# A change to a kernel

A Trainium2 kernel in Tile. Each change is traced through the code before it is run; then its result is given, and at the end why.

## The inputs

From the reference program:

~~~python
D_MODEL = 1024
BATCH = 1
SEQ = 256
DEPTH = 2
DEC_BATCH = 1
DEC_SEQ = 32
PAST_LEN = 128
CHUNK = 64
N_META = 16
QBLOCK = 128
MLA_HEADS = 4
MLA_Q_LORA = 256
MLA_KV_LORA = 128
MLA_NOPE = 64
MLA_ROPE = 32
MLA_V = 64
ROPE_THETA = 10000.0
SB_HEADS = 4
SB_DH = 64
DIFF_HEADS = 4
DIFF_DQK = 32
DIFF_DV = 64
DSA_HEADS = 4
DSA_DH = 64
IDX_HEADS = 8
IDX_DIM = 32
DSA_TOPK = 256
N_BRANCH = 4
BR_W = 256
D_FF = 4 * D_MODEL
T5_BUCKETS = 32
T5_MAX_DIST = 128
LN_EPS = 1e-5
RMS_EPS = 1e-6
NEG_INF = -1e30
DN_ALPHA = (2 * DEPTH) ** 0.25
DN_BETA = (8 * DEPTH) ** -0.25
IN_SIZES = (MLA_Q_LORA, MLA_KV_LORA, MLA_ROPE,
            SB_HEADS * SB_DH, SB_HEADS * SB_DH, SB_HEADS * SB_DH,
            DIFF_HEADS * 2 * DIFF_DQK, DIFF_HEADS * 2 * DIFF_DQK, DIFF_HEADS * DIFF_DV,
            DSA_HEADS * DSA_DH, DSA_HEADS * DSA_DH, DSA_HEADS * DSA_DH,
            IDX_HEADS * IDX_DIM, IDX_DIM, IDX_HEADS,
            N_BRANCH * D_MODEL)
D_IN = int(sum(IN_SIZES))
~~~

The reference program's inputs, by name, type and shape:

~~~text
x_prompt: float32 [1, 256, 1024]
x_sample: float32 [1, 32, 1024]
cache_mla_kv: float32 [2, 1, 128, 128]
cache_mla_pe: float32 [2, 1, 128, 32]
cache_sb_k: float32 [2, 1, 128, 4, 64]
cache_sb_v: float32 [2, 1, 128, 4, 64]
cache_diff_k: float32 [2, 1, 128, 4, 2, 32]
cache_diff_v: float32 [2, 1, 128, 4, 64]
cache_dsa_k: float32 [2, 1, 128, 4, 64]
cache_dsa_v: float32 [2, 1, 128, 4, 64]
cache_dsa_kidx: float32 [2, 1, 128, 32]
meta: float32 [16, 1024]
ln_in_g: float32 [1024]
ln_in_b: float32 [1024]
w_in: float32 [2, 1024, 7112]
mla_qnorm_g: float32 [2, 256]
mla_w_uq: float32 [2, 256, 384]
mla_kvnorm_g: float32 [2, 128]
mla_w_uk: float32 [2, 128, 4, 64]
mla_w_uv: float32 [2, 128, 4, 64]
diff_lambda: float32 [2, 4, 32]
diff_subln_g: float32 [2, 64]
rel_bias: float32 [32, 8]
w_br: float32 [2, 4, 256, 1024]
w_out: float32 [2, 1024, 1024]
ln1_g: float32 [2, 1024]
ln1_b: float32 [2, 1024]
w_ff1: float32 [2, 1024, 4096]
b_ff1: float32 [2, 4096]
w_ff2: float32 [2, 4096, 1024]
b_ff2: float32 [2, 1024]
ln2_g: float32 [2, 1024]
ln2_b: float32 [2, 1024]
~~~

## The kernel

This version passes the check below. Parts that the changes do not touch are left out, as marked.

~~~python
import math
from contextlib import ExitStack
import numpy as np
import concourse.bass as bass
import concourse.tile as tile
from concourse import mybir
from concourse._compat import with_exitstack
F32 = mybir.dt.float32
F32R = mybir.dt.float32r
BF16 = mybir.dt.bfloat16
AF = mybir.ActivationFunctionType
OP = mybir.AluOpType
AX = mybir.AxisListType
PSUM = bass.MemoryType.PSUM
L = 2
D = 1024
KT = 8
NM, NP, NS, NPAST = 16, 256, 32, 128
TP = NM + NP
T = TP + NS
KW = TP + NPAST + NS
ALPHA = (2 * L) ** 0.25
RMS_EPS, LN_EPS = 1e-6, 1e-5
NEG = -1e30
TOPK_P, TOPK_S = 64, (NPAST + NS) // 4
RL = 335
RP = RL + 64
CG = [(16 + 64 * c, 80 + 64 * c) for c in range(4)]
PLACE = [0, 1, 3, 2]
C_ID, C_DUP64, C_DUP32, C_BLK, C_CS, C_SEL = 0, 128, 256, 384, 512, 512
C_N = C_CS + 304
P_LN = 16
P_QN, P_KVN, P_SUB, P_L1G, P_L1B, P_F1B, P_F2B, P_L2G, P_L2B, P_N = 0, 2, 3, 4, 12, 20, 52, 60, 68, 76
BLK = {}
# ... lines 35 to 38 left out
NCH = sum(v[1] for v in BLK.values())
OUTS = {'y': (D, T), 'ckv': (L, 128, T), 'kpe': (L, 32, T), 'sbk': (L, 256, T), 'sbv': (L, T, 256),
        'dfk': (L, 256, T), 'dfv': (L, T, 256), 'dsk': (L, 256, T), 'dsv': (L, T, 256), 'ki': (L, 32, T)}
@with_exitstack
def trunk(ctx: ExitStack, tc, I, O):
    nc = tc.nc
    PE, ACT, DVE, POOL, SP = nc.tensor, nc.scalar, nc.vector, nc.gpsimd, nc.sync
    ep = lambda *a, **k: ctx.enter_context(tc.tile_pool(*a, **k))
# ... lines 47 to 52 left out
    def bank2(name):
        return ps.tile([128, 2, 512], F32, name=name, tag="at", bufs=2)
    def bank(name):
        return ps.tile([128, 512], F32, name=name, tag="mm", bufs=4)
    def a_tile(shape, name, dt=F32):
        return sb.tile(shape, dt, name=name, tag="a", bufs=8)
    def g_tile(shape, name, dt=F32):
        return sb.tile(shape, dt, name=name, tag="g", bufs=8)
    def o_tile(shape, name, dt=F32):
        return sb.tile(shape, dt, name=name, tag="o", bufs=4)
    def e_tile(shape, name, dt=F32):
        return sb.tile(shape, dt, name=name, tag="e", bufs=7)
    def s_tile(shape, name):
        return sb.tile(shape, F32, name=name, tag="s", bufs=12)
    def behind(inst, first):
        if first is not None:
            tc.add_manual_dep(inst.ins, first.ins.name, mybir.DependencyInfo(
                mybir.DependencyClass.NoSync, mybir.DependencyReason.DATA), reason="issue order")
        return inst
    vec = cst.tile([128, P_LN + L * P_N], F32, name="vec")
    con = cst.tile([128, C_N], F32, name="con")
# ... lines 74 to 78 left out
    CS = con[:, C_CS:C_CS + T]
    ones = cst.tile([128, 128], F32, name="ones")
    trir = cst.tile([128, 128], F32R, name="trir")
    DVE.memset(ones, 1.0 / D)
    nones = cst.tile([128, 128], F32R, name="nones")
    DVE.tensor_scalar(nones, ones, -1.0 * D, None, op0=OP.mult)
    negb = cst.tile([128, 512], BF16, name="negb")
    identb = cst.tile([128, 128], BF16, name="identb")
    dupb = cst.tile([128, 128], BF16, name="dupb")
    xh = cst.tile([128, KT, T + 2], F32R, name="xh")
    xl = cst.tile([128, KT, T + 2], F32R, name="xl")
    PT0 = cst.tile([128, 4, TP], F32, name="PT0")
    PT1 = cst.tile([128, 4, 192], F32, name="PT1")
    PT2 = cst.tile([128, 4, 96], F32, name="PT2")
    PTP = cst.tile([128, 4, 32], F32, name="PTP")
    dscr = dr.tile([2, 2, 128, RP + 1], F32, name="dscr")
    bias_c = [[cst.tile([128, 2, w], F32, name=f"bc{b}{c}") for c, (_, w) in enumerate(CG)] for b in range(2)]
    bias_s = [cst.tile([128, NPAST + NS], F32, name=f"bs{b}") for b in range(2)]
    bias_m = [cst.tile([128, NM], F32, name=f"bm{b}") for b in range(2)]
    tabs = {}
    def table(b):
        tab = tabs[b] = g_tile([128, 2, RL], "tab")
        p = bank2("tabp")
        for j in range(2):
            for half in range(2):
                h = 4 * b + PLACE[2 * j + half]
                PE.matmul(p[64 * half:64 * half + 64, j, :RL], rb[:, RL + h:RL + h + 1].to_broadcast([32, 64]),
                          rb[:, 0:RL], start=True, stop=True)
        DVE.tensor_copy(tab, p[:, :, :RL])
    def setup_lane():
        yield
        SP.dma_start(con, I['con'])
        yield
        negf, tri = e_tile([128, 512], "negf"), e_tile([128, 128], "tri")
        SP.dma_start(tri, I['tri'])
        SP.dma_start(negf, I['neg'])
# ... lines 115 to 118 left out
        for b in (1, 0):
# ... lines 120 to 126 left out
            for c in (3, 2, 1, 0):
                q0, w = CG[c]
                SP.dma_start(bias_c[b][c], bass.AP(tensor=dscr.tensor, offset=base + 64 + 271 - q0,
                                                   ap=[[RP, 128], [128 * (RP + 1), 2], [1, w]]))
            for t, w, k in ((bias_s[b], NPAST + NS, 271 - NPAST), (bias_m[b], NM, 271)):
                for j in range(2):
                    SP.dma_start(t[64 * j:64 * j + 64], bass.AP(
# ... lines 134 to 138 left out
        def __init__(self, l, name, i, mm, after=None, now=False, pre=None, mid=None, lo=DVE, hold=0, lag=1, one=None):
            self.l, self.c, self.mm, self.after, self.pre, self.mid = l, BLK[name][0] + i, mm, after, pre, mid
            self.lo, self.hold, self.lag, self.one, self.n = lo, hold, 0 if now else lag, one, 0
    def load(st):
        st.raw = wp.tile([128, 1024], F32, name="raw", tag="raw", bufs=4)
        SP.dma_start(st.raw, I['w'][st.l, st.c])
    def split(st):
        st.hi = wp.tile([128, 1024], F32R, name="whi", tag="whi", bufs=3)
        exp, last = Norm.chain
        Norm.chain = (None, None)
        behind(ACT.activation(st.hi, st.raw, AF.Copy), exp)
        st.lo_t = wp.tile([128, 1024], F32R, name="wlo", tag="wlo", bufs=3)
        behind(st.lo.tensor_tensor(st.lo_t, st.raw, st.hi.bitcast(F32), OP.subtract), last if st.lo is DVE else None)
    def mm3(out, st, wcol, mh, ml, start, stop):
        PE.matmul(out, st.hi[:, wcol], mh, start=start, stop=False)
        PE.matmul(out, st.hi[:, wcol], ml, start=False, stop=False)
        PE.matmul(out, st.lo_t[:, wcol], mh, start=False, stop=stop)
    def rsqrt(v, n, out=None):
        y = out if out is not None else e_tile([128, T], "y")[:, :n]
        ACT.activation(y, v, AF.Ln)
        rsqrt.exp = ACT.activation(y, y, AF.Exp, scale=-0.5)
        DVE.scalar_tensor_tensor(v, v, -0.5, y, op0=OP.mult, op1=OP.mult)
        DVE.tensor_tensor(v, v, y, OP.mult)
        rsqrt.last = DVE.scalar_tensor_tensor(y, v, 1.5, y, op0=OP.add, op1=OP.mult)
        return y
    class Norm:
        chain = (None, None)
        def __init__(self, r, c0, g, b):
            self.r, self.c0, self.g, self.b = r, c0, g, b
            t = g_tile([128, 2, T], "nsum")
            self.s = [t[:, i] for i in range(2)]
        def rk(self, kt):
            return self.r[kt // 4][:, kt % 4, self.c0:T]
        def part(self, kt, eng, operand=True):
            if operand:
                self.operand_of(kt)
            self.sums(kt, eng, eng)
        def operand_of(self, kt):
            c0, g, r = self.c0, vec[:, self.g + kt:self.g + kt + 1], self.rk(kt)
            if kt == 0:
                for a, sign in ((0, -1.0), (1, 1.0)):
                    gb, h = vec[:, self.g + 8 * a:self.g + 8 * a + 8], xh[:, :, T + a]
                    ACT.activation(h, gb, AF.Copy, scale=sign)
                    DVE.scalar_tensor_tensor(xl[:, :, T + a], gb, sign, h.bitcast(F32), op0=OP.mult, op1=OP.subtract)
            ACT.activation(xh[:, kt, c0:T], r, AF.Copy, scale=g)
            DVE.scalar_tensor_tensor(xl[:, kt, c0:T], r, g, xh[:, kt, c0:T].bitcast(F32),
                                     op0=OP.mult, op1=OP.subtract)
        def sums(self, kt, e2, e1):
            r = self.rk(kt)
            s1, s2 = (s[:, self.c0:] for s in self.s)
            if kt == 0:
                ACT.activation(s2, r, AF.Square)
                e1.tensor_copy(s1, r)
            else:
                sq = e_tile([128, T], "sq")[:, self.c0:]
                ACT.activation(sq, r, AF.Square)
                Norm.last_sum = e1.tensor_tensor(s1, s1, r, OP.add)
                e2.tensor_tensor(s2, s2, sq, OP.add)
        def sums_early(self, kt):
            r, s1 = self.rk(kt), self.s[0]
            if kt == 0:
                self.sq, self.p = [], bank2("st")
            sq = self.s[1] if kt == 4 else e_tile([128, T], "sq")
            ACT.activation(sq, r, AF.Square)
            self.sq.append(sq)
# ... lines 204 to 209 left out
        def square_sum(self, kt):
            PE.matmul(self.p[:, 1, :T], ones, self.sq[kt], start=kt == 0, stop=kt == 4, skip_group_check=True)
        def stats(self):
# ... lines 213 to 216 left out
            else:
                p = bank2("st")
                for i in range(2):
                    PE.matmul(p[:, i, c0:T], ones, self.s[i][:, c0:], start=True, stop=True)
            self.mu, self.rs = (s[:, c0:] for s in self.s)
            v, mm = (e_tile([128, T], k)[:, c0:] for k in ("v", "mm"))
            ACT.activation(mm, p[:, 0, c0:T], AF.Square)
            ACT.activation(self.mu, p[:, 0, c0:T], AF.Copy)
# ... lines 225 to 228 left out
        def center(self, kt, eng):
            i = eng.tensor_tensor(self.rk(kt), self.rk(kt), self.mu, OP.subtract)
            if eng is DVE:
                behind(i, self.last_u)
            return i
        def scale(self, kt, eng):
            eng.tensor_tensor(self.rk(kt), self.rk(kt), self.rs, OP.mult)
        def gain(self, kt):
            DVE.scalar_tensor_tensor(self.rk(kt), self.rk(kt), vec[:, self.g + kt:self.g + kt + 1], self.rs,
                                     op0=OP.mult, op1=OP.mult)
        def operand(self, kt):
            b, h = vec[:, self.b + kt:self.b + kt + 1], xh[:, kt, self.c0:T]
            ACT.activation(h, self.rk(kt), AF.Identity, bias=b)
            DVE.scalar_tensor_tensor(xl[:, kt, self.c0:T], self.rk(kt), b, h.bitcast(F32),
                                     op0=OP.add, op1=OP.subtract)
        def fold(self, p, a, scale=1.0, bias=None):
            c0 = self.c0
            gb = s_tile([128, 2], "gb")
            if bias is None:
                DVE.tensor_scalar(gb[:, 1:2], p[:, T + 1:T + 2], scale, None, op0=OP.mult)
            else:
                DVE.tensor_tensor(gb[:, 1:2], p[:, T + 1:T + 2], bias, OP.add)
            u = e_tile([128, T], "u")
            self.last_u = behind(DVE.scalar_tensor_tensor(u[:, a:], self.mu[:, a - c0:], p[:, T:T + 1], p[:, a:T],
                                                          op0=OP.mult, op1=OP.add), self.last)
            return u, gb[:, 1:2]
    norm = [None]
    def layer(l):
# ... lines 257 to 260 left out
        R = {}
        done = set()
        lock = [None]
        def add(*a, **k):
            steps.append(Step(l, *a, **k))
            return steps[-1]
        def feat(name, i, after, width, fold=False, **k):
            box = {}
            def one(st, kt, k):
                if st.n == 0:
                    box['p'] = bank("fp")
                w = slice(c0 if width == 'q' else 0, T + 2 if fold else T)
                PE.matmul(box['p'][:, w], (st.lo_t if k == 2 else st.hi)[:, 128 * kt:128 * kt + 128],
                          (xl if k == 1 else xh)[:, kt, w], start=st.n == 0, stop=st.n == 3 * KT - 1)
                st.n += 1
            def mm(st, half):
                for kt in range(4 * half, 4 * half + 4):
                    for k in range(3):
                        one(st, kt, k)
            k['one'] = one
            return add(name, i, mm, lambda st: after(box['p']), **k)
        def q_after(dst, scale, nrm):
            def after(p):
                if nrm is None:
                    ACT.activation(dst()[:, c0:T], p[:, c0:T], AF.Copy, scale=scale)
                else:
                    u, b = nrm.fold(p, c0, scale)
                    DVE.tensor_tensor(u[:, c0:], u[:, c0:], nrm.rs[:, c0 - nrm.c0:], OP.mult)
                    ACT.activation(dst()[:, c0:T], u[:, c0:], AF.Identity, scale=scale, bias=b)
            return after
        def k_after(t, j, out_name, past):
            def after(p):
                k = t()
                ACT.activation(k[:, j, 0:TP], p[:, 0:TP], AF.Copy)
                DVE.tensor_copy(k[:, j, TP + NPAST:KW], p[:, TP:T])
                o = O[out_name][l].rearrange("(j p) t -> p j t", p=128)
                SP.dma_start(o[:, j, 0:TP], k[:, j, 0:TP])
                SP.dma_start(o[:, j, TP:T], k[:, j, TP + NPAST:KW])
            return after
        def v_steps(blk, key, **kw):
            def after(i):
                def f(p):
                    t = R[key, i] = sb.tile([128, T], F32, name="vf", tag="vf", bufs=1)
                    ACT.activation(t, p[:, 0:T], AF.Copy)
                    done.add((key, i))
                return f
            for i in range(2):
                feat(blk, i, after(i), 'k', **kw)
# ... lines 309 to 329 left out
        GROUPS = [3, 2, 1, 0, 's'] + (['m'] if l == 0 else [])
        hr = lambda h: slice(64 * (h % 2), 64 * (h % 2) + 64)
        def scores(g, qf, kf, sel=None):
            p = bank2("sc")
            if g in ('s', 'm'):
                q0, k0, w = (TP, TP, NPAST + NS) if g == 's' else (0, 0, NM)
                for h in range(4):
                    o = 32 * PLACE[h]
                    PE.matmul(p[o:o + 32, 0, :w], qf(h, slice(q0, q0 + 32)), kf(h, slice(k0, k0 + w)),
                              start=True, stop=True)
                return p[:, 0:1, :w], w
            q0, w = CG[g]
            if sel is not None:
                r = slice(64 * (g % 2), 64 * (g % 2) + 64)
                for j in range(2):
                    PE.matmul(p[:, j, :w], dupb[r], sel[r, :w], start=True, stop=False, skip_group_check=True)
            for h in range(4):
                j, o = h // 2, 64 * (PLACE[h] % 2)
                PE.matmul(p[o:o + 64, j, :w], qf(h, slice(q0, q0 + 64)), kf(h, slice(0, w)),
                          start=sel is None, stop=True, skip_group_check=True)
            return p[:, :, :w], w
        def softmax(src, n, w):
            mx = s_tile([128, 2], "mx")
            DVE.tensor_reduce(mx[:, :n], src, axis=AX.X, op=OP.max, negate=True)
            sm = s_tile([128, 2], "sm")
            e = e_tile([128, 2, w], "e")
            for j in range(n):
                ACT.activation(e[:, j], src[:, j], AF.Exp, bias=mx[:, j:j + 1], accum_out=sm[:, j:j + 1])
            rc = s_tile([128, 2], "rc")
            DVE.reciprocal(rc[:, :n], sm[:, :n])
            for j in range(n):
                DVE.tensor_scalar(e[:, j], e[:, j], rc[:, j:j + 1], None, op0=OP.mult)
            return e
        def put_pt(g, e, w):
            p = bank("tp")
            def turn(c, j, k0, kn):
                off = 0 if kn > 64 or k0 == 0 else 64
                PE.transpose(p[0:off + kn, c:c + 128], e[:, j, k0 - off:k0 + kn], ident)
                return p[off:off + kn]
# ... lines 369 to 373 left out
            if g == 'm':
                PE.matmul(p[0:16, 0:128], e[:, 0, 0:16], ident, start=True, stop=True)
                DVE.tensor_copy(PT0[0:16, :, 0:16], p[0:16, 0:128].rearrange("k (h q) -> k h q", h=4)[:, :, 0:16])
                return
            q0 = CG[g][0]
            tiles = [(PT0, 0, 0, min(w, 128))]
            if w > 128:
# ... lines 381 to 383 left out
            for t in (tiles[:2], tiles[2:]):
                if t and t[0][0] is PT2:
                    yield
                    p = bank("tp")
                rows = [[turn(256 * i + 128 * j, j, k0, kn) for j in range(2)][0]
                        for i, (_, _, k0, kn) in enumerate(t)]
                for i, (pt, qoff, k0, kn) in enumerate(t):
                    dst = pt[0:kn, :, q0 - qoff:q0 - qoff + 64]
                    src = rows[i][:, 256 * i:256 * i + 256].rearrange("k (h q) -> k h q", h=4)
                    if i == 0:
                        ACT.activation(dst, src, AF.Copy)
                    else:
                        DVE.tensor_copy(dst, src)
        def pipeline(units, front, lag=2):
            q = []
            for u in units:
                q.append(front(u))
                if len(q) > lag:
                    a = q.pop(0)
                    if a:
                        yield from put_pt(*a)
                yield
            for a in q:
                if a:
                    yield from put_pt(*a)
                yield
        def av_pt(vt):
            return lambda h: [(vt[:, 0, 64 * h:64 * h + 64], PT0[:, PLACE[h], c0:TP], c0, TP),
                              (vt[:, 1, 64 * h:64 * h + 64], PT1[:, PLACE[h]], 80, TP),
                              (vt[:, 2, 64 * h:64 * h + 64], PT2[:, PLACE[h]], 208, T),
                              (vt[:, 3, 64 * h:64 * h + 64], PTP[:, PLACE[h]], TP, T)]
        def av_pair(p, j, terms):
            tt = [terms(2 * j), terms(2 * j + 1)]
            n = len(tt[0])
            for i in range(n):
                for half in range(2):
                    vv, pp, a, b = tt[half][i]
                    PE.matmul(p[64 * half:64 * half + 64, j, a:b], vv, pp, start=i == 0, stop=True,
                              skip_group_check=True)
        def av(terms):
            po = bank2("av")
            for j in range(2):
                av_pair(po, j, terms)
            return po
        def o_put(key, src):
            o = R[key] = o_tile([128, 2, 2, T], key, F32R)
            ACT.activation(o[:, 0, :, c0:], src, AF.Copy)
            DVE.tensor_tensor(o[:, 1, :, c0:], src, o[:, 0, :, c0:].bitcast(F32), OP.subtract)
            done.add(key)
        def need(*keys):
            while not all(k in done for k in keys):
                yield
        def take(name):
            while lock[0] is not None:
                yield
            lock[0] = name
        def rope(p, scale, a, out):
            DVE.scalar_tensor_tensor(out, p[64:96, a:T], scale, CS[64:96, a:], op0=OP.mult, op1=OP.mult)
            t = e_tile([128, T], "t2")[64:96, a:]
            DVE.scalar_tensor_tensor(t, p[96:128, a:T], scale, CS[96:128, a:], op0=OP.mult, op1=OP.mult)
            POOL.tensor_tensor(out, out, t, OP.add)
        def misc_after(p):
# ... lines 446 to 453 left out
            SP.dma_start(O['ki'][l][:, TP:T], kiT[0:32, TP + NPAST:KW])
            wiT = R['wiT'] = e_tile([128, T], "wiT")
            DVE.tensor_copy(wiT[32:64], p[32:64, 0:T])
            R['SEL'] = g_tile([128, 864 + T], "SEL")
            KPE = R['KPE'] = R['SEL'][:, 864:]
# ... lines 459 to 461 left out
        def lane_d():
# ... lines 463 to 468 left out
            for c in range(4):
                r = 64 * (c % 2)
                PE.matmul(pw[r:r + 64, 8 * (c // 2):8 * (c // 2) + 8], wiT[32:64, CG[c][0]:CG[c][0] + 64],
                          con[32:64, C_SEL:C_SEL + 8], start=True, stop=True)
            for qd in range(4):
                PE.matmul(pw[32 * qd:32 * qd + 32, 16:18], wiT[32:64, TP:T],
                          con[32:64, C_SEL + 8 + 2 * qd:C_SEL + 10 + 2 * qd], start=True, stop=True)
            WI = sb.tile([128, 18], F32, name="WI", tag="WI", bufs=1)
            DVE.tensor_copy(WI, pw[:, 0:18])
            WB = CG[3][1]
            sels = {'s': R['SEL'][:, 0:NPAST + NS]}
            for b in range(2):
                w = CG[2 * b + 1][1]
                sels[b] = R['SEL'][:, 160 + 160 * b:160 + 160 * b + (w + 1) // 2].bitcast(BF16)
            rounds = []
            def run_rounds(n):
                for f in rounds[:n]:
                    f()
                del rounds[:n]
            def index(b, part, acc, w):
                p = bank2("ix")
                if b == 's':
                    for s in range(2):
# ... lines 492 to 495 left out
                else:
                    for half in range(2):
                        for s in range(2):
                            h = 2 * part + s
                            r, q0 = 32 * (h % 4), CG[2 * b + (half + s) % 2][0]
                            o = 64 * ((half + s) % 2)
                            PE.matmul(p[o:o + 64, s, :w], DQ[r:r + 32, 2 + h // 4, q0:q0 + 64],
                                      kiT[r:r + 32, 0:w], start=True, stop=True)
                    cols = [8 * b + 4 * s + part for s in range(2)]
                rl = e_tile([128, 2, w], "rl")
                ACT.activation(rl, p[:, :, :w], AF.Relu)
                for s in range(2):
# ... lines 508 to 512 left out
            def select(b, acc, w):
                wk = [sb.tile([128, WB], F32, name="wk", tag="wk", bufs=1)[:, :w], acc]
# ... lines 515 to 518 left out
                else:
                    DVE.memset(acc[0:64, CG[2 * b][1]:w], -1e38)
                n = (TOPK_S if b == 's' else TOPK_P) // 8
                def rnd(i):
                    def f():
                        src, dst = wk[1 - i % 2], wk[i % 2]
                        m8 = s_tile([128, 8], "m8")
                        DVE.max(m8, src)
                        DVE.match_replace(dst, in_to_replace=m8, in_values=src, imm_value=-3e38)
                        if i == n - 1:
                            DVE.tensor_scalar(sels[b], dst, -1e38, NEG, op0=OP.is_gt, op1=OP.mult)
                    return f
                rounds.extend(rnd(i) for i in range(n))
            for b in (1, 0, 's'):
                w = NPAST + NS if b == 's' else CG[2 * b + 1][1]
                acc = sb.tile([128, WB], F32, name="acc", tag="acc", bufs=1)[:, :w]
                for part in range(1 if b == 's' else 4):
                    index(b, part, acc, w)
                    yield
                if b == 's':
                    yield
                select(b, acc, w)
                for _ in range(3):
                    run_rounds(3)
                    yield
            while rounds:
                run_rounds(3)
                yield
            yield from need('DK')
            yield from take('D')
            def front(g):
                src, w = scores(g, lambda h, c: DQ[hr(h), h // 2, c], lambda h, c: R['DK'][hr(h), h // 2, c],
                                None if g in ('s', 'm') else sels[g // 2])
                n = src.shape[1]
                s = e_tile([128, 2, w], "s")
                if g == 'm':
                    DVE.tensor_tensor(s[:, 0], src[:, 0], bias_m[1], OP.add)
                elif g == 's':
                    POOL.tensor_tensor(s[:, 0], bias_s[1], sels['s'], OP.add)
                    DVE.tensor_tensor(s[:, 0], src[:, 0], s[:, 0], OP.add)
                else:
                    DVE.tensor_tensor(s, src, bias_c[1][g], OP.add)
                return g, softmax(s[:, :n], n, w), w
            yield from pipeline(GROUPS, front)
            yield from need('VD')
            po = av(av_pt(R['VD']))
            lock[0] = None
            o_put('oD', po[:, :, c0:T])
        lam_init = 0.8 - 0.6 * math.exp(-0.3 * l)
        def lane_c():
            yield from need('CQ')
            yield
            lt = e_tile([128, 2, 32], "lt")
            lv = e_tile([128, 2, 2, 32], "lv")
            SP.dma_start(lv, I['lam'][l].rearrange("(o a b) c -> o a b c", o=1, a=2).to_broadcast([128, 2, 2, 32]))
            yield
            yield
            DVE.tensor_tensor(lt, lv[:, :, 0], lv[:, :, 1], OP.mult)
            lam = sb.tile([128, 4], F32, name="lam", tag="lam", bufs=1)
            DVE.tensor_reduce(lam[:, 0:2], lt, axis=AX.X, op=OP.add)
            ACT.activation(lam[:, 0:2], lam[:, 0:2], AF.Exp)
            DVE.tensor_tensor(lam[:, 2:3], lam[:, 1:2], lam[:, 0:1], OP.subtract)
            DVE.tensor_scalar(lam[:, 2:3], lam[:, 2:3], -lam_init, None, op0=OP.add)
            DVE.tensor_scalar(lam[:, 3:4], pcol(P_SUB), 1.0 - lam_init, None, op0=OP.mult)
            yield from need('CK', 'CQ')
            yield from take('C')
            CQ, CK = R['CQ'], R['CK']
            cur = {}
            def rows(src, bias, w, out):
                s = e_tile([128, 2, w], "s")
                DVE.tensor_tensor(s, src, bias[:, None, :].to_broadcast([128, 2, w]), OP.add)
                mx = s_tile([128, 2], "mx")
                DVE.tensor_reduce(mx, s, axis=AX.X, op=OP.max, negate=True)
                sm = s_tile([128, 2], "sm")
                for i in range(2):
                    ACT.activation(s[:, i], s[:, i], AF.Exp, bias=mx[:, i:i + 1], accum_out=sm[:, i:i + 1])
                rc = s_tile([128, 2], "rc2")
                DVE.reciprocal(rc, sm)
                DVE.tensor_tensor(rc[:, 1:2], rc[:, 1:2], lam[:, 2:3], OP.mult)
                DVE.tensor_scalar(s[:, 0], s[:, 0], rc[:, 0:1], None, op0=OP.mult)
                DVE.scalar_tensor_tensor(out, s[:, 1], rc[:, 1:2], s[:, 0], op0=OP.mult, op1=OP.add)
            def front(u):
                g, j = u
                p = bank2("sc")
                if g in ('s', 'm'):
                    q0, k0, w = (TP, TP, NPAST + NS) if g == 's' else (0, 0, NM)
                    for h in range(4):
                        for i in range(2):
                            r, o = 64 * (h % 2) + 32 * i, 32 * PLACE[h]
                            PE.matmul(p[o:o + 32, i, :w], CQ[r:r + 32, h // 2, q0:q0 + 32],
                                      CK[r:r + 32, h // 2, k0:k0 + w], start=True, stop=True)
                    bias = bias_s[0] if g == 's' else bias_m[0]
                else:
                    q0, w = CG[g]
                    for i in range(2):
                        for half in range(2):
                            r, o = 64 * half + 32 * i, 64 * (PLACE[2 * j + half] % 2)
                            PE.matmul(p[o:o + 64, i, :w], CQ[r:r + 32, j, q0:q0 + 64],
                                      CK[r:r + 32, j, 0:w], start=True, stop=True)
                    bias = bias_c[0][g][:, j]
                if j == 0:
                    cur['e'] = e_tile([128, 2, w], "e")
                rows(p[:, :, :w], bias, w, cur['e'][:, j])
                if g in ('s', 'm') or j == 1:
                    return g, cur['e'], w
            units = [(g, j) for g in GROUPS for j in range(1 if g in ('s', 'm') else 2)]
            yield from pipeline(units, front)
            yield from need('VC')
            po = av(av_pt(R['VC']))
            lock[0] = None
            oc = o_tile([128, 2, T], "oc")[:, :, c0:]
            DVE.tensor_copy(oc, po[:, :, c0:T])
            sqs = []
            for j in range(2):
                sq = e_tile([128, T], "sqc")
                ACT.activation(sq[:, c0:], po[:, j, c0:T], AF.Square)
                sqs.append(sq)
            yield
            pr = bank2("rms")
            for j in range(2):
                PE.matmul(pr[:, j, c0:T], blk64, sqs[j][:, c0:], start=True, stop=True)
            for j in range(2):
                v = e_tile([128, T], "v")[:, c0:]
                DVE.tensor_scalar(v, pr[:, j, c0:T], RMS_EPS, None, op0=OP.add)
                rs = rsqrt(v, T - c0)
                DVE.scalar_tensor_tensor(oc[:, j], oc[:, j], lam[:, 3:4], rs, op0=OP.mult, op1=OP.mult)
            yield
            o_put('oC', oc)
        def lane_b():
            yield from need('BK', 'BQ')
            BQ, BK = R['BQ'], R['BK']
            PIECES = ((0, 0, 128, 0, TP, 0), (0, 128, 128, 128, TP, 272), (0, 240, 32, 240, TP, 416),
                      (32, TP + NPAST, 32, TP, T, 448), (0, TP, 128, TP, T, 480))
            aw = []
            for j in range(2):
                pz = bank2("z")
                tt = []
                hi = o_tile([128, 2, 512], "thi", F32R)
                for half in range(2):
                    PE.matmul(pz[:, half], identb, negb, start=True, stop=True, skip_group_check=True)
                for p0, k0, kn, qa, qb, o0 in PIECES:
                    for half in range(2):
                        r = slice(64 * half, 64 * half + 64)
                        PE.matmul(pz[p0:p0 + kn, half, o0:o0 + qb - qa], BK[r, j, k0:k0 + kn], BQ[r, j, qa:qb],
                                  start=False, stop=True, skip_group_check=True)
                for half in range(2):
                    z = pz[:, half]
                    t = e_tile([128, 512], "t")
                    ACT.activation(t, z, AF.Abs)
                    ACT.activation(t, t, AF.Exp, scale=-1.0)
                    ACT.activation(t, t, AF.Ln, bias=1.0)
                    DVE.scalar_tensor_tensor(t, z, 0.0, t, op0=OP.max, op1=OP.add)
                    th, tl = hi[:, half], sb.tile([128, 512], F32R, name="tl", tag="tl", bufs=2)
                    ACT.activation(th, t, AF.Copy)
                    DVE.tensor_tensor(tl, t, th.bitcast(F32), OP.subtract)
                    tt.append((th, tl))
# ... lines 675 to 699 left out
        def ckv_after(p):
            R['lat'] = g_tile([128, 4, T], "lat")
            t = R['ckr'] = R['lat'][:, 0]
            ACT.activation(t, p[:, 0:T], AF.Copy)
            sq = R['cks'] = R['lat'][:, 1]
            ACT.activation(sq, p[:, 0:T], AF.Square)
            done.add('ackv')
        def cq_after(j):
            def after(p):
                if j == 0:
                    R['cq'] = g_tile([128, 2, T], "cq")
                    R['cqs'] = [None, None]
                ACT.activation(R['cq'][:, j, c0:], p[:, c0:T], AF.Copy)
                sq = R['cqs'][j] = R['lat'][:, 2 + j]
                ACT.activation(sq[:, c0:], p[:, c0:T], AF.Square)
                if j == 1:
                    POOL.tensor_tensor(sq[:, c0:], sq[:, c0:], R['cqs'][0][:, c0:], OP.add)
                    done.add('acq')
            return after
        def lane_a0():
# ... lines 720 to 726 left out
            PE.matmul(pr[:, 0:T], ones, R['cks'], start=True, stop=True)
            v = e_tile([128, T], "v")
            DVE.tensor_scalar(v, pr[:, 0:T], 8.0, RMS_EPS, op0=OP.mult, op1=OP.add)
            rs = rsqrt(v, T)
# ... lines 731 to 739 left out
            PE.matmul(pr[:, c0:T], ones, R['cqs'][1][:, c0:], start=True, stop=True)
            v = e_tile([128, T], "v")[:, c0:]
            DVE.tensor_scalar(v, pr[:, c0:T], 4.0, RMS_EPS, op0=OP.mult, op1=OP.add)
            rs = rsqrt(v, T - c0)
# ... lines 744 to 752 left out
            KA = R['KA'] = [a_tile([96, 2, KW], f"KA{i}") for i in range(2)]
# ... lines 754 to 767 left out
            POOL.memset(vt[64:128, 2], 0.0)
            p = bank2("va")
            for k0, p0, kn, i in ((0, 0, 128, 0), (128, 0, 128, 1), (240, 0, 32, 2), (TP + NPAST, 32, 32, 2),
                                  (TP, 0, 128, 3)):
# ... lines 772 to 777 left out
        def lane_a():
            yield from need('QA', 'VA')
            yield from take('A')
            QA, KA, vt = R['QA'], R['KA'], R['VA']
            def front(g):
                src, w = scores(g, lambda h, c: QA[:, h, c], lambda h, c: KA[h // 2][:, h % 2, c])
                return g, softmax(src, src.shape[1], w), w
            yield from pipeline(GROUPS, front)
            po = av(av_pt(vt))
            lock[0] = None
            o_put('oA', po[:, :, c0:T])
        def uq_mm(st, half):
            assert 'cqr' in done
            if half == 0:
                R['QA'] = a_tile([96, 4, T], "QA")
            cqr, QA, sc = R['cqr'], R['QA'], 96.0 ** -0.5
            for h in (0, 1) if half == 0 else (2, 3):
                p = bank("uq")
                for k in range(2):
                    mm3(p[:, c0:T], st, slice(512 * k + 128 * h, 512 * k + 128 * h + 128),
                        cqr[:, 0, k, c0:], cqr[:, 1, k, c0:], k == 0, k == 1)
                ACT.activation(QA[0:64, h, c0:], p[0:64, c0:T], AF.Copy, scale=sc)
                rope(p, sc, c0, QA[64:96, h, c0:])
            if half == 1:
                done.add('QA')
        def d_pre():
            R['DQ'] = a_tile([128, 4, T], "DQ")
            qq = a_tile([128, 4, T], "CBQ")
            R['CQ'], R['BQ'] = qq[:, 0:2], qq[:, 2:4]
        def mark(f, key):
            def after(p):
                f(p)
                done.add(key)
            return after
# ... lines 812 to 814 left out
        def apply1():
            for kt in range(8):
                nm.center(kt, DVE)
        def apply2():
            for kt in range(8):
                nm.gain(kt)
        feat('dq', 0, q_after(qcol('DQ', 0), 0.125, nm), 'q', fold=True, pre=apply1)
        feat('dq', 1, q_after(qcol('DQ', 1), 0.125, nm), 'q', fold=True, pre=apply2)
        feat('cq', 0, q_after(qcol('CQ', 0), 32.0 ** -0.5, nm), 'q', fold=True)
        feat('cq', 1, mark(q_after(qcol('CQ', 1), 32.0 ** -0.5, nm), 'CQ'), 'q', fold=True)
        feat('bq', 0, q_after(qcol('BQ', 0), 0.125, nm), 'q', fold=True)
        feat('bq', 1, mark(q_after(qcol('BQ', 1), 0.125, nm), 'BQ'), 'q', fold=True)
        def misc_pre():
            for kt in range(8):
                nm.operand(kt)
            if c0:
                POOL.memset(R['BQ'][:, :, 0:c0], 0.0)
            R['kiT'] = sb.tile([128, KW], F32, name="kiT", tag="ki", bufs=1)
            SP.dma_start(R['kiT'][:, TP:TP + NPAST], I['pki'][l])
            R['DK'] = a_tile([128, 2, KW], "DK")
            SP.dma_start(R['DK'][:, :, TP:TP + NPAST], I['pk'][l, 0])
# ... lines 836 to 838 left out
        def ck_pre():
            R['CK'] = a_tile([128, 2, KW], "CK")
            SP.dma_start(R['CK'][:, :, TP:TP + NPAST], I['pk'][l, 2])
# ... lines 842 to 845 left out
        def bk_pre():
            R['BK'] = a_tile([128, 2, KW], "BK")
            SP.dma_start(R['BK'][:, :, TP:TP + NPAST], I['pk'][l, 1])
# ... lines 849 to 852 left out
        def gate_step(n, d, **k):
            def after(p):
                if d % 4 == 0:
                    gates[n, d // 4] = g_tile([128, 4, T], "gt")
                t = gates[n, d // 4][:, :, c0:]
                DVE.tensor_scalar(t[:, d % 4], p[:, c0:T], -80.0, None, op0=OP.max)
                if d % 2:
                    h = t[:, d % 4 - 1:d % 4 + 1]
                    ACT.activation(h, h, AF.Exp, scale=-1.0)
                    ACT.activation(h, h, AF.Ln, bias=1.0)
                    ACT.activation(h, h, AF.Exp, scale=-1.0)
                if d % 4 == 3:
                    done.add(('g', n, d // 4))
# ... lines 866 to 921 left out
            def mm(st, half):
                if half == 0:
                    box['p'] = bank("op")
                if d == 0 and half == 0:
                    R['r'] = [a_tile([128, 4, T], "r") for _ in range(2)]
                    n1['n'] = Norm(R['r'], c0, pv + P_L1G, pv + P_L1B)
                for kt in range(4 * half, 4 * half + 4):
                    mm3(box['p'][:, c0:T], st, slice(128 * kt, 128 * kt + 128), R['mh', kt // 4][:, kt % 4, c0:],
                        R['ml', kt // 4][:, kt % 4, c0:], kt == 0, kt == KT - 1)
            def after(st):
                n = n1['n']
                r = n.rk(d)
                DVE.scalar_tensor_tensor(r, xl[:, d, c0:T].bitcast(F32), ALPHA, box['p'][:, c0:T],
                                         op0=OP.mult, op1=OP.add)
                DVE.scalar_tensor_tensor(r, xh[:, d, c0:T].bitcast(F32), ALPHA, r, op0=OP.mult, op1=OP.add)
                n.part(d, DVE if d == 7 else POOL)
# ... lines 938 to 941 left out
        def ff1_step(f):
            box = {}
            def mm(st, half):
                if half == 0:
                    box['p'] = bank("f1")
                    if f == 0:
                        R['ht'] = {}
                    if f % 4 == 0:
                        al = o_tile if f < 8 else a_tile if f < 20 else g_tile
                        for part in range(2):
                            R['ht'][f // 4, part] = al([128, 4, T], "ht", F32R)
                for kt in range(4 * half, 4 * half + 4):
                    mm3(box['p'][:, c0:T + 2], st, slice(128 * kt, 128 * kt + 128), xh[:, kt, c0:], xl[:, kt, c0:],
                        kt == 0, kt == KT - 1)
            def after(st):
                n = n1['n']
                u, b = n.fold(box['p'], c0, bias=pcol(P_F1B + f))
                u = u[:, c0:]
                times = POOL.tensor_tensor(u, u, n.rs, OP.mult)
                def rest():
                    ACT.activation(u, u, AF.Relu, bias=b)
                    ACT.activation(u, u, AF.Square)
                    ACT.activation(hh(0, f), u, AF.Copy)
                    DVE.tensor_tensor(hh(1, f), u, hh(0, f).bitcast(F32), OP.subtract)
# ... lines 966 to 972 left out
            def mid():
                if f == 1:
                    n1['n'].stats()
            def pre():
                if f == 3:
                    ag = R['ag'] = sb.tile([128, 2, 8], F32, name="ag", tag="ag", bufs=1)
                    DVE.tensor_scalar(ag[:, 0], vec[:, pv + P_L1G:pv + P_L1G + 8], ALPHA, None, op0=OP.mult)
                    DVE.scalar_tensor_tensor(ag[:, 1], vec[:, pv + P_L1B:pv + P_L1B + 8], ALPHA,
                                             vec[:, pv + P_F2B:pv + P_F2B + 8], op0=OP.mult, op1=OP.add)
# ... lines 982 to 984 left out
        def ff2_step(d, cidx):
            def mm(st, half):
                if half == 0 and cidx == 0:
                    R['p2'] = bank("f2")
                    if d == 0:
                        last = l + 1 == L
                        n1['m'] = Norm(R['r'], c0, pv + P_L2G, pv + P_L2B)
                        norm[0] = n1['m']
                for i in range(4 * half, 4 * half + 4):
                    f = 8 * cidx + i
                    mm3(R['p2'][:, c0:T], st, slice(128 * i, 128 * i + 128), hh(0, f), hh(1, f), f == 0, f == 31)
                if half == 1 and cidx == 3:
                    R['pp', d] = R['p2']
            def after(st):
                m = n1['m']
                DVE.tensor_tensor(m.rk(d), m.rk(d), R['pp', d][:, c0:T], OP.add)
                if d == 7 and l + 1 == L:
                    m.sq = e_tile([128, T], "sq")[:, c0:]
                    ACT.activation(m.sq, m.rk(7), AF.Square)
                else:
                    m.part(d, DVE if d == 7 else POOL, operand=l + 1 < L)
# ... lines 1006 to 1011 left out
    def chain(*gens):
        for g in gens:
            yield from g
            yield
    warm = bank("warm")
    for _ in range(10):
# ... lines 1018 to 1025 left out
        def __init__(self, l):
            self.l = l
        def __getattr__(self, k):
            return getattr(late[self.l], k)
# ... lines 1030 to 1037 left out
    def load_x(kt, eng):
        eng.dma_start(r0[kt // 4][:, kt % 4], xr[:, kt])
    def load_half(st, h, eng):
        if h == 0:
            st.raw = wp.tile([128, 1024], F32, name="raw", tag="raw", bufs=4)
        c = slice(512 * h, 512 * h + 512)
        eng.dma_start(st.raw[:, c], I['w'][st.l, st.c, :, c])
    def split_half(st, h):
        if h == 0:
            st.hi = wp.tile([128, 1024], F32R, name="whi", tag="whi", bufs=3)
            st.lo_t = wp.tile([128, 1024], F32R, name="wlo", tag="wlo", bufs=3)
        c = slice(512 * h, 512 * h + 512)
        ACT.activation(st.hi[:, c], st.raw[:, c], AF.Copy)
        DVE.tensor_tensor(st.lo_t[:, c], st.raw[:, c], st.hi[:, c].bitcast(F32), OP.subtract)
    A, B = queue[:2]
    START = [0, (A, 0), 1, 2, (B, 0), 3, (A, 1), 4, 5, (B, 1), 6, 7]
# ... lines 1054 to 1056 left out
    for n, a in enumerate(START):
        eng = ACT if a in (1, 3, 5) or a == (A, 0) else SP
        if isinstance(a, int):
            load_x(a, eng)
# ... lines 1061 to 1079 left out
    for st in (A, B):
        for kt in range(8):
            for k in range(3):
                order.append((max(t_of[kt], t_of[st, kt // 4]) + (0, 0.3, 0.3)[k], st is B, kt, k, st))
    for kt in range(5):
        order.append((t_of[kt] + 4 if kt < 4 else 99, 2, kt, 0, None))
    order.sort(key=lambda o: o[:4])
    def start(st, half):
        if half == 1:
            for _, _, kt, k, s in order:
                if s:
                    s.one(s, kt, k)
                else:
                    n0.square_sum(kt)
            n0.stats()
    A.mm, B.mm = (lambda st, half: None), start
    active.append(setup_lane())
    def by_block(a, b, half):
        for kt in range(4 * half, 4 * half + 4):
            for st in (a, b):
                for k in range(3):
                    st.one(st, kt, k)
    prev, pending, held = None, [], []
    for i, st in enumerate(queue):
# ... lines 1104 to 1112 left out
        def lane(k):
            for g in active[k::2]:
                try:
                    next(g)
                except StopIteration:
                    dead.append(g)
        dead = []
        if st.pre:
            st.pre()
        both = prev is not None and prev.hold == 2
        lane(0)
        if both:
# ... lines 1125 to 1156 left out
    n, ALL = T - m.c0, range(8)
    p = bank2("st")
    ct = bank2("ct")
    by_pe = [1, 2, 3, 4, 5, 6]
    cen = {1: ct[:, 0, :n], 2: ct[:, 1, :n]}
# ... lines 1162 to 1166 left out
        PE.matmul(cen[kt], ident, m.rk(kt), start=True, stop=False, skip_group_check=True)
    mu, m.rs = (s[:, m.c0:] for s in m.s)
    v, mm = (e_tile([128, T], k)[:, m.c0:] for k in ("v", "mm"))
    ACT.activation(mm, p[:, 0, :n], AF.Square)
    first = DVE.scalar_tensor_tensor(v, p[:, 1, :n], LN_EPS, mm, op0=OP.add, op1=OP.subtract)
# ... lines 1172 to 1176 left out
        PE.matmul(cen[kt], ident, mu, start=False, stop=True, skip_group_check=True)
# ... lines 1178 to 1182 left out
    for kt in (1, 2, 0, 3, 4, 7, 5, 6):
        g, b = (vec[:, o + kt:o + kt + 1] for o in (m.g, m.b))
        (POOL if kt in (0, 7) else DVE).tensor_tensor(m.rk(kt), cen[kt], m.rs, OP.mult)
        ACT.activation(m.rk(kt), m.rk(kt), AF.Identity, scale=g, bias=b)
        (ACT if kt == 6 else SP).dma_start(yo[:, kt, NM:], m.rk(kt))
def _t5_bucket(rel):
    n = np.abs(rel)
    nf = np.maximum(n, 1).astype(np.float32)
    large = 8 + (np.log(nf / np.float32(8)) / np.float32(math.log(16.0)) * np.float32(8)).astype(np.int32)
    return np.where(rel > 0, 16, 0) + np.where(n < 8, n, np.minimum(large, 15))
def _consts():
# ... lines 1194 to 1214 left out
    neg[:, 480:512] = 0.0
    for p0, pn, k0, q0, q1, o0 in ((0, 128, 0, 0, TP, 0), (0, 112, 128, 128, TP, 272), (0, 32, 240, 240, TP, 416),
                                   (32, 32, TP, TP, T, 448)):
        k, q = k0 + np.arange(pn)[:, None], np.arange(q0, q1)[None]
        neg[p0:p0 + pn, o0:o0 + q1 - q0] = np.where(k < q, 0.0, NEG)
    tri = np.where(i[:, None] >= i[None], -1.0, 0.0)
    return c, neg, tri, oh
def _layout(inp):
# ... lines 1223 to 1231 left out
    W = np.zeros((L, NCH, 128, 1024), np.float32)
    def put(name, i, blk):
        W[:, BLK[name][0] + i] = blk
    def feat(a):
        return a.reshape(L, 8, 128, 128).transpose(0, 2, 1, 3).reshape(L, 128, 1024)
# ... lines 1237 to 1278 left out
def _unpack(r):
    y = r['y'].T
    tr = lambda n: r[n].transpose(0, 2, 1)
    rows = {'ckv': tr('ckv'), 'kpe': tr('kpe'), 'sbk': tr('sbk'), 'sbv': r['sbv'], 'dfk': tr('dfk'),
            'dfv': r['dfv'], 'dsk': tr('dsk'), 'dsv': r['dsv'], 'ki': tr('ki')}
    shp = {'ckv': (128,), 'kpe': (32,), 'sbk': (4, 64), 'sbv': (4, 64), 'dfk': (4, 2, 32), 'dfv': (4, 64),
           'dsk': (4, 64), 'dsv': (4, 64), 'ki': (32,)}
    out = [y[NM:TP][None], y[TP:][None]]
    for a, b in ((0, TP), (TP, T)):
        for n in ('ckv', 'kpe', 'sbk', 'sbv', 'dfk', 'dfv', 'dsk', 'dsv', 'ki'):
            out.append(rows[n][:, a:b].reshape((L, 1, b - a) + shp[n]))
    return tuple(np.ascontiguousarray(o) for o in out)
def kernel(**inputs):
    import concourse.bacc as bacc
    from concourse.bass_utils import run_bass_kernel_spmd
    arrays = _layout(inputs)
    nc = bacc.Bacc("TRN2", target_bir_lowering=False, num_devices=1)
    I = {k: nc.dram_tensor("in_" + k, v.shape, F32, kind="ExternalInput").ap() for k, v in arrays.items()}
    O = {k: nc.dram_tensor("out_" + k, s, F32, kind="ExternalOutput").ap() for k, s in OUTS.items()}
    with tile.TileContext(nc, schedule_with_timeline_sim=True) as tc:
        trunk(tc, I, O)
    r = run_bass_kernel_spmd(nc, [{"in_" + k: v for k, v in arrays.items()}], core_ids=[0])
    return _unpack({k: r.results[0]["out_" + k] for k in OUTS})
~~~

## The check

Each version is built for the chip and then run in the instruction-level simulator with its race detector on. The run must end, and the outputs must be finite and agree with the reference within bounds. A version can fail by a data race, a semaphore race, a deadlock, NaN or inf, wrong values, a read of memory that it has not written, or a refusal by the build. The simulator fills memory that was never written with NaN and refuses most reads of bytes that still belong to an earlier tile. Tile gives a tile its slot at its first write; tiles of one tag take their slots in the order in which the code first writes them, while other ready work may be reordered; a deadlock over slots is found when the kernel is built.

## Change 1, to the kernel above

~~~diff
--- before.py
+++ after.py
@@ -583,7 +583,6 @@
             yield from need('CK', 'CQ')
             yield from take('C')
             CQ, CK = R['CQ'], R['CK']
-            cur = {}
             def rows(src, bias, w, out):
                 s = e_tile([128, 2, w], "s")
                 DVE.tensor_tensor(s, src, bias[:, None, :].to_broadcast([128, 2, w]), OP.add)
@@ -597,31 +596,39 @@
                 DVE.tensor_tensor(rc[:, 1:2], rc[:, 1:2], lam[:, 2:3], OP.mult)
                 DVE.tensor_scalar(s[:, 0], s[:, 0], rc[:, 0:1], None, op0=OP.mult)
                 DVE.scalar_tensor_tensor(out, s[:, 1], rc[:, 1:2], s[:, 0], op0=OP.mult, op1=OP.add)
-            def front(u):
-                g, j = u
-                p = bank2("sc")
+            def front(g):
+                if g is None:
+                    return None
                 if g in ('s', 'm'):
+                    p = bank2("sc")
                     q0, k0, w = (TP, TP, NPAST + NS) if g == 's' else (0, 0, NM)
                     for h in range(4):
                         for i in range(2):
                             r, o = 64 * (h % 2) + 32 * i, 32 * PLACE[h]
                             PE.matmul(p[o:o + 32, i, :w], CQ[r:r + 32, h // 2, q0:q0 + 32],
                                       CK[r:r + 32, h // 2, k0:k0 + w], start=True, stop=True)
-                    bias = bias_s[0] if g == 's' else bias_m[0]
+                    e = e_tile([128, 2, w], "e")
+                    rows(p[:, :, :w], bias_s[0] if g == 's' else bias_m[0], w, e[:, 0])
+                    return g, e, w
+                q0, w = CG[g]
+                if 2 * w > 512:
+                    pj = [bank2("sc")[:, :, :w] for _ in range(2)]
                 else:
-                    q0, w = CG[g]
+                    p = bank2("sc")
+                    pj = [p[:, :, w * j:w * j + w] for j in range(2)]
+                for j in range(2):
                     for i in range(2):
                         for half in range(2):
                             r, o = 64 * half + 32 * i, 64 * (PLACE[2 * j + half] % 2)
-                            PE.matmul(p[o:o + 64, i, :w], CQ[r:r + 32, j, q0:q0 + 64],
+                            PE.matmul(pj[j][o:o + 64, i], CQ[r:r + 32, j, q0:q0 + 64],
                                       CK[r:r + 32, j, 0:w], start=True, stop=True)
-                    bias = bias_c[0][g][:, j]
-                if j == 0:
-                    cur['e'] = e_tile([128, 2, w], "e")
-                rows(p[:, :, :w], bias, w, cur['e'][:, j])
-                if g in ('s', 'm') or j == 1:
-                    return g, cur['e'], w
-            units = [(g, j) for g in GROUPS for j in range(1 if g in ('s', 'm') else 2)]
+                e = e_tile([128, 2, w], "e")
+                for j in range(2):
+                    rows(pj[j], bias_c[0][g][:, j], w, e[:, j])
+                return g, e, w
+            units = []
+            for g in GROUPS:
+                units += [g] if g in ('s', 'm') else [g, None]
             yield from pipeline(units, front)
             yield from need('VC')
             po = av(av_pt(R['VC']))
~~~

### Trace

1. The hunks.
- Hunk 1 removes `cur = {}` from `lane_c`, a Python dict only.
- Hunk 2, head: `front` takes `g` alone and returns None for a `None` unit. The 's'/'m' branch allocates its own `bank2("sc")` (tag "at", bufs 2) and `e` (tag "e", bufs 7), calls `rows` into `e[:, 0]` and returns.
- Hunk 2, middle: for a chunk group both j are issued in one unit. If `2 * w > 512`, two "at" tiles; otherwise one tile with j at columns `w*j : w*j+w`. All eight matmuls come first, then two `rows` calls.
- Hunk 2, tail: `units` becomes `[3, None, 2, None, 1, None, 0, None, 's', ('m')]`.

2. Shapes. `CG` = (16,80), (80,144), (144,208), (208,272) as (q0, w).
- g=3: 2w = 544 > 512, two tiles, each `[128, 2, 272]`.
- g=2: 416, g=1: 288, g=0: 160, one tile each.
- A `bank2` tile is `[128, 2, 512]` fp32, so index i picks one 2 KiB bank. For g=2, j=1 covers columns 208:416, inside 512. Each matmul output stays in one bank, and bounds hold.

3. Values. Does one j's `start=True` damage the other j's scores in the shared bank? The Trainium skill, "PSUM — Partial Sum Buffer", states that a first matmul clears the written-bits, not the data, over its bank and quadrants. Every matmul here has `start=True, stop=True`, so none accumulates. The j=0 columns keep their data when j=1 clears the bits. The VectorE read in `DVE.tensor_tensor(s, src, bias..., OP.add)` sees both intact.

4. Coverage. `PLACE = [0, 1, 3, 2]`, `o = 64 * (PLACE[2*j+half] % 2)`.
- j=0: half 0 gives o=0, half 1 gives o=64.
- j=1: half 0 gives PLACE[2]=3, o=64; half 1 gives PLACE[3]=2, o=0.
- For each (j, i) partitions 0:128 and all w columns are written before `rows` reads. The bias `bias_c[0][g][:, j]` and target `e[:, j]` match the old pairing. For 's'/'m', `put_pt` reads `e[:, 0, 0:16]` in the printed 'm' branch; the 's' branch is left out, and only `e[:, 0]` was written before as well.

5. Row tiles and banks. The row tile is `r = 64*half + 32*i`, K=32, from `CQ[r:r + 32, ...]`. Listing the matmuls in issue order for a single-tile group as (row, bank, partitions):
- m1 j0 i0 h0: row 0, bank 0, 0:64
- m2 j0 i0 h1: row 64, bank 0, 64:128
- m3 j0 i1 h0: row 32, bank 1, 0:64
- m4 j0 i1 h1: row 96, bank 1, 64:128
- m5 j1 i0 h0: row 0, bank 0, 64:128
- m6 j1 i0 h1: row 64, bank 0, 0:64
- m7 j1 i1 h0: row 32, bank 1, 64:128
- m8 j1 i1 h1: row 96, bank 1, 0:64

6. Do two row tiles meet in one bank and quadrant? m2 (row 64) and m5 (row 0) both write bank 0, partitions 64:128. m1 (row 0) and m6 (row 64) both write bank 0, partitions 0:64. In bank 1, m4 (row 96) meets m7 (row 32) on 64:128, and m3 (row 32) meets m8 (row 96) on 0:64. The flip of `PLACE` for j=1 is what swaps the row tile on each partition half. The same skill page states that two TensorE writes from different row tiles of one tiling mode into one bank and quadrant raise the collision error, that a different address in the same bank and quadrant still collides, and that software must synchronise them.

7. Does anything order these pairs? The pairs write disjoint columns (0:w against w:2w), so no data dependency links them. All operands, `CQ` and `CK` for both j, are complete after `need('CK', 'CQ')`, so no wait falls between m4 and m5. Tile gives two TensorE instructions queue order only, which does not cover different row tiles writing one bank. The Trainium skill, "TensorE: Matmul & The Clock Gate", states that matmuls start and end in program order but that those on distinct row groups run concurrently, a few nanoseconds apart. m2, m3, m4, m5 use rows 64, 32, 96, 0, four distinct row groups, so m5 may start while m2 still streams its 208 columns. Likewise m4 to m7 use rows 96, 0, 64, 32. Start order does not keep these writes apart.

8. Why the old code was clear. Each (g, j) had its own `bank2`, so only m1 to m4 shared a tile, and each bank and partition half had exactly one writer. The new g=3 path keeps that, with two live tiles in separate banks. The hazard first appears at g=2, the third unit, in layer 0, and repeats for g=1 and g=0. The unchanged `scores` uses `p[o:o + 64, j, :w]` with j as the bank, one row tile per half.

9. "at" slots. At g=3 both slots of "at" are written before either is read. Can this block? Each of the two tiles waits for a free slot of the tag. If other lanes hold both "at" slots with tiles whose readers are traced after a later `yield`, and their releases need work queued behind these writes, a cycle would form. In the printed lanes `sc`, `ix`, `av`, `rms` tiles are read within the same step as written, so those releases precede. In `lane_b`, `pz` is read inside the j loop, and its later use is in lines left out; `sums_early` holds `st` only at startup. A slot deadlock is possible but not shown by printed lines.

10. "e" slots. Per group: `e` plus two `s`. `e` is first written by the last instruction of `rows` for j=0, after the first `s`. With lag 2, g=3's `e` is consumed when the third unit (g=2) is appended: live are e3, e2 and up to two `s`, four of 7. In the old code g=3's `e` left after unit (2,1), so it is now consumed one step earlier, which lowers pressure. Tag "s" takes three tiles per `rows`, six of 12.

11. `pipeline` handles None through `if a:`. The unit count is unchanged at 9 or 10, and the drain loop puts the last entries. `put_pt` order 3, 2, 1, 0, s, m is preserved under the lock.

12. Weighing. Values, coverage and bounds close in steps 2 to 4. The slot deadlock of step 9 has no printed cycle. The fault of steps 6 and 7 is in the instruction stream on every schedule: unsynchronised writes from different row tiles into one bank and quadrant, first at g=2. The forecast is a PSUM bank conflict reported as a data race, with a smaller chance that the builder refuses it or inserts a wait.

Verdict before the run: it fails with a data race (chance of passing: 17 in 100).

### Result

The version failed with a data race.

~~~text
PsumBankConflict: PSUM bank conflict (core 0): PE WRITE(sc_995) and the earlier PE WRITE(sc_995) both use PSUM bank 6, partitions 64-95, and nothing orders them: the earlier instruction is PE instruction #448 and engine PE is only synchronized with PE instructions through #415. PSUM collision: two Tensor Engine matmuls from different row tiles (stationary operands at SBUF partitions 64 and 0, tiling mode 32x64) write the same PSUM bank quadrant (partitions 64-127 and 64-127) without ordering. The PE array runs different row tiles of one tiling mode concurrently; on trn2 this is NRT error 1004 (PSUM_COLLISION) at 4 or more fp32 columns per matmul and silently wrong sums at 1-2 columns.
Prior Instruction I-997 :  PE Matmult out=[dt.float32@sc_995_set+65536:[[1024, 64], [1, 208]]] in=[dt.float32@CK_721_set+55296:[[864, 32], [1, 208]], dt.float32@CBQ_218_set+77968:[[1216, 32], [1, 64]]] start_tensor_calc=True stop_tensor_calc=True tile_size=(32, 64) tile_position=(64, 64) 
Current Instruction I-1000 :  PE Matmult out=[dt.float32@sc_995_set+65744:[[1024, 64], [1, 208]]] in=[dt.float32@CK_721_set+432:[[864, 32], [1, 208]], dt.float32@CBQ_218_set+448:[[1216, 32], [1, 64]]] start_tensor_calc=True stop_tensor_calc=True tile_size=(32, 64) tile_position=(0, 64) 
~~~

## Trying a fix

Steps 6 and 7 found it: I-997 is m2 and I-1000 is m5 of `g=2`. Offsets 65536 and 65744 differ by `w=208`; row tiles 64 and 0 meet in bank 6. This repair orders j=1's matmuls after j=0's, keeping the shared tile.

~~~diff
--- before.py
+++ after.py
@@ -617,4 +617,5 @@
                     p = bank2("sc")
                     pj = [p[:, :, w * j:w * j + w] for j in range(2)]
+                e = e_tile([128, 2, w], "e")
                 for j in range(2):
                     for i in range(2):
@@ -623,6 +624,4 @@
                             PE.matmul(pj[j][o:o + 64, i], CQ[r:r + 32, j, q0:q0 + 64],
                                       CK[r:r + 32, j, 0:w], start=True, stop=True)
-                e = e_tile([128, 2, w], "e")
-                for j in range(2):
                     rows(pj[j], bias_c[0][g][:, j], w, e[:, j])
                 return g, e, w
~~~

The j=0 add in `rows` now reads both banks after m1 to m4 and before m5 to m8. Tile serialises two engines on one bank of a tensor, disjoint columns included, so m5 waits for that add, and through it for m2. Slot counts and first-write order of "at", "e" and "s" stay. The risks are a bank edge that Tile does not draw and a later fault hidden so far; both look small. Chance of passing: 86 in 100.

The patched version passed the check.

The run confirms the cure: it passed the check, though the patched version was not run on a chip. In the shared tile of `g=2`, 1 and 0, the wait through the DVE add orders j=1's matmuls after j=0's. Given up is the issue of all eight matmuls before `rows`; the single unit per group and the shared tile stay. For g=3, whose two tiles needed no such order, `rows` also moves between the two sets.

## Why change 1 failed

The Trainium skill, "PSUM — Partial Sum Buffer", decides: different row tiles of one tiling mode may not write one bank and quadrant unsynchronised. Between two matmuls that write one tile, with no other engine's access to the bank between them, Tile gives queue order only. Before the change one tile per (g, j) protected these lines, with one row tile per bank half. The fault is more than the check's: at 208 columns the page gives error 1004 on a chip (not run).

The trace in hindsight. Steps 6 and 7 decided it, and their conclusion holds. One reason in step 7 is false: `need` only holds the lane until the keys are in `done` while the code is traced, so it does not show that the operands are complete. A wait for operands would in any case not order m5 after m2.

Step 8 is false in "one row tile per half" for `scores`: with `sel`, `dupb[r]` also writes `p[:, j, :w]` on all partitions.

Step 9 rested in part on left-out lines of `lane_b`. The failing version was built with two "at" tiles at g=3 and reached the simulator, so the slot deadlock did not occur there. Of the smaller chances in step 12, the builder neither refused nor inserted a wait.

To carry over. When several matmul outputs share one PSUM bank, list each matmul's row tile, bank and output partitions. Two different row tiles of one tiling mode on one bank and quadrant can collide even at disjoint columns unless something orders them, so check any placement table that swaps the halves.
